# A change to a kernel

A Trainium2 kernel in raw Bass. Each change is traced through the code before it is run; then its result is given, and at the end why.

## The inputs

From the reference program:

~~~python
D_MODEL = 1024
BATCH = 1
SEQ = 256
DEPTH = 1
MOBA_HEAD_DIM = 64
MOBA_HEADS = (D_MODEL // 2) // MOBA_HEAD_DIM
MOBA_WIDTH = MOBA_HEADS * MOBA_HEAD_DIM
MOBA_BLOCK = 256
MOBA_TOPK = 3
Q_BLOCK = 128
GLA_HEADS = 4
GLA_VAL_DIM = (D_MODEL // 2) // GLA_HEADS
GLA_KEY_DIM = GLA_VAL_DIM // 2
GLA_VWIDTH = GLA_HEADS * GLA_VAL_DIM
GLA_KWIDTH = GLA_HEADS * GLA_KEY_DIM
GLA_GATE_RANK = 16
GLA_GATE_TAU = 16.0
GLA_CHUNK = 64
MIX_WIDTH = MOBA_WIDTH + GLA_VWIDTH
IN_COLS = 3 * MOBA_WIDTH + 2 * GLA_KWIDTH + 2 * GLA_VWIDTH + GLA_GATE_RANK
D_FF = 256 * ((8 * D_MODEL // 3 + 255) // 256)
CONV_WIDTH = 3
ROPE_THETA = 10000.0
EPS = 1e-6
CHUNK = 64
D_FF_2 = 2816
FFN_RES_WEIGHT = 0.5
ADA_SUBLAYERS = 3
ADA_WIDTH = ADA_SUBLAYERS * 3 * D_MODEL
MLA_HEADS = 8
MLA_Q_RANK = 256
MLA_KV_RANK = 128
MLA_NOPE = 64
MLA_ROPE = 32
MLA_V = 64
CA_HEADS = 8
CA_HEAD_DIM = 64
CA_LEFT_CHUNKS = 8
CA_BAND = CA_LEFT_CHUNKS + 1
MAX_REL_DIST = 256
CA_WIDTH = CA_HEADS * CA_HEAD_DIM
def setup_inputs(seed=0):
    out = dict(first_inputs(seed))
    for name, value in second_inputs(seed + 1).items():
        if name != "x":
            out[name + "_2"] = value
    return out
def setup_inputs(seed=0):
    import zlib
    import numpy as np
    out = dict(_drawn_inputs(seed))
    spreads = {}
    factors = {'attn_norm_g': 2.708,
     'b_gate': 3.076,
     'gla_norm_g': 6.217,
     'ffn_norm_g': 3.948,
     'conv_b': 3.994,
     'final_norm_g': 2.769,
     'mla_q_norm_2': 8.0,
     'mla_kv_norm_2': 3.218,
     'rel_bias_2': 4.312,
     'ffn2_norm_2': 3.782}
    for name, (base, spread) in spreads.items():
        noise = np.random.default_rng([zlib.crc32(name.encode()), seed]).standard_normal(out[name].shape)
        drawn = base * np.exp(spread * noise) if base else spread * noise
        out[name] = __import__('jax').numpy.asarray(drawn.astype(out[name].dtype))
    for name, factor in factors.items():
        out[name] = (out[name] * factor).astype(out[name].dtype)
    return out
~~~

## The kernel

This version passes the check below. Parts that the changes do not touch are left out, as marked.

~~~python
from contextlib import ExitStack
import numpy as np
import concourse.bass as bass
from concourse import mybir
P = 128
D = 1024
S = 256
KC = D // P
DFF = 2816
FT = DFF // P
HALF = 1024
NSLOT = 4
# ... lines 13 to 18 stand in the diff
C_OUT1 = C_IN1 + 12
C_UP = [C_OUT1 + 4, 0, 0]
C_DN = [C_UP[0] + FT, 0, 0]
C_UP[1] = C_DN[0] + FT // 2
C_DN[1] = C_UP[1] + FT
C_IN2 = C_DN[1] + FT // 2
C_UQ = C_IN2 + 6
C_UV = C_IN2 + 7
C_CAV = C_IN2 + 8
C_GATE = C_IN2 + 10
C_BR = C_IN2 + 18
C_OUT2 = C_BR + 4
C_UP[2] = C_OUT2 + 4
# ... lines 32 to 49 left out
def build(nc, w, ada_w, x_in, cols_in, tab_in, gmask_in, glr_in, gup_in, bias_in, c_in, pos_in, out):
# ... lines 51 to 57 left out
    with ExitStack() as ctx:
        sb = lambda name, shape, dt=F32: ctx.enter_context(nc.sbuf_tensor(name, shape, dt))
        sem = lambda name: ctx.enter_context(nc.semaphore(name))
        raw = sb("raw", [P, NSLOT, HALF])
        w_hi = sb("w_hi", [P, NSLOT, HALF], F32R)
        w_lo = sb("w_lo", [P, NSLOT, HALF], F32R)
        X = sb("X", [P, KC, S])
        xn = sb("xn", [P, KC, S])
        xh = sb("xh", [P, KC, S], F32R)
        xl = sb("xl", [P, KC, S], F32R)
        rstd = sb("rstd", [P, S])
        sd = sb("sd", [P, 2, S])
# ... lines 70 to 74 left out
        mod = sb("mod", [P, 3, 24])
        modA = sb("modA", [P, 3, KC])
# ... lines 77 to 98 left out
        b1 = phase([("qT", [P, 4, S], F32), ("kz", [P, 2, 4, S], F32), ("mv", [P, 2, 512], F32),
                    ("gv", [P, 2, 512], F32), ("gq", [P, 2, S], F32), ("gkz", [P, 2, 2, S], F32),
                    ("gr", [P, 4, S], F32), ("G", [P, 2, S], F32), ("E", [P, 2, 2, S], F32),
                    ("QL", [P, 2, 2, S], F32), ("KL", [P, 2, 2, 2, S], F32), ("AT0", [P, 4, S], F32),
                    ("AT1", [P, 4, P], F32), ("og", [P, 4, S], F32), ("qraw", [P, 2, 2 * S], F32),
                    ("rt", [P, 2, 2 * S], F32), ("glr", [P, S], F32), ("w_glr", [P, 128], F32),
# ... lines 105 to 115 left out
        ps = ctx.enter_context(nc.psum_tensor("ps", [P, 8, 512], F32))
        x_landed = [sem(f"x_landed{i}") for i in range(4)]
# ... lines 118 to 121 left out
        hi_ready, lo_ready, half_used = sem("hi_ready"), sem("lo_ready"), sem("half_used")
        bank_free = [sem("bank0_free"), sem("bank1_free")]
        mean_ready, consts_ready, pool_zero = sem("mean_ready"), sem("consts_ready"), sem("pool_zero")
        resid_done, sq_done, ss_done, sd_done, rstd_done, eps_mixed = map(
            sem, ("resid_done", "sq_done", "ss_done", "sd_done", "rstd_done", "eps_mixed"))
        xt_ready, xh_ready, xl_ready = map(sem, ("xt_ready", "xh_ready", "xl_ready"))
        own_act, own_dve, own_pool = sem("own_act"), sem("own_dve"), sem("own_pool")
        cv_base, cv_gate, cv_own, sg_done, av_done, ah_done, act_ready, down_full = map(
            sem, ("cv_base", "cv_gate", "cv_own", "sg_done", "av_done", "ah_done", "act_ready", "down_full"))
# ... lines 131 to 135 left out
        lv_d, lv_e, lv_q, lv_k, lv_full, lv_copied = map(sem, ("lv_d", "lv_e", "lv_q", "lv_k", "lv_full", "lv_copied"))
        go_full, go_sq, go_ss, go_sd, gr_silu, go_v, yg_hi, yg_ready = map(
            sem, ("go_full", "go_sq", "go_ss", "go_sd", "gr_silu", "go_v", "yg_hi", "yg_ready"))
# ... lines 139 to 142 left out
        pe_rot, pe_done, br_used, br_done, mh_ready, ml_ready, bm_ready = map(
            sem, ("pe_rot", "pe_done", "br_used", "br_done", "mh_ready", "ml_ready", "bm_ready"))
# ... lines 145 to 150 left out
        def over(ap, n):
            return ap.unsqueeze(1).to_broadcast([ap.shape[0], n, ap.shape[1]])
        def slot(h):
# ... lines 154 to 159 stand in the diff
            def mark(self, ins):
                ins.then_inc(self.s, 1)
                self.n += 1
            def wait(self):
                self.eng.wait_ge(self.s, self.n)
        def bank_use(c):
            other = [(d, 4 if d in (C_OUT1, C_OUT2) else FT // 2) for d in DOWN] + [(C_BR, 4)]
            return c - sum(n for d, n in other if c > d) + 4 * (c > C_UQ) + (c > C_UV)
# ... lines 168 to 170 left out
        def _(sp):
            def load(h, k):
                sp.dma_start(raw[:, k, :], w[h, :, :] if isinstance(h, int) else w[ds(h, 1), :, :].rearrange("a p n -> (a p) n")).then_inc(raw_landed[k], 16)
            for p in range(4):
                sp.dma_start(pair(X, p), x_in[:, 2 * p:2 * p + 2, :]).then_inc(x_landed[p], 16)
            for k in range(NSLOT):
                load(k, k)
            with sp.Fori(1, NHALF // NSLOT) as i:
                for k in range(NSLOT):
                    sp.wait_ge(lo_ready, i * NSLOT + (k - NSLOT + 1))
                    load(i * NSLOT + k, k)
            for h in range(NHALF // NSLOT * NSLOT, NHALF):
# ... lines 183 to 189 stand in the diff
        def _(pool):
            own = Own(pool, own_pool)
            for j, n in enumerate((D, 256, 128)):
# ... lines 193 to 196 left out
            own.mark(pool.memset(ident[:, :], 0.0))
            own.wait()
# ... lines 199 to 205 left out
            for l in range(LEVELS + 1):
# ... lines 207 to 211 left out
                for par in range(2):
                    ins = pool.tensor_tensor(b1["KL"][:, l % 2, par, :, :], b1["gkz"][:, par, :, :], b1["E"][:, l % 2, :, :], ALU.mult)
                ins.then_inc(lv_k, 1)
            def load_ada(n, k):
                src = ada_w[n, :, :] if isinstance(n, int) else ada_w[ds(n, 1), :, :].rearrange("a p n -> (a p) n")
                pool.dma_start(ada_raw[:, k, :], src).then_inc(ada_landed[k], 16)
# ... lines 218 to 246 left out
            pool.wait_ge(half_used, 2 * C_IN2)
# ... lines 248 to 252 left out
            for h in range(8):
                ins = pool.tensor_tensor(b2["bm"][:, h, :], b2["bm"][:, h, :], table("chunked", S), ALU.add)
            ins.then_inc(bm_ready, 1)
        @block.tensor
        def _(pe):
            def three(o, lh, ll, rh, rl, start, stop):
                pe.matmul(o, lh, rh, start=start, stop=False, skip_group_check=True)
                pe.matmul(o, lh, rl, start=False, stop=False, skip_group_check=True)
                return pe.matmul(o, ll, rh, start=False, stop=stop, skip_group_check=True)
            def keep_clock(bank, n):
                for _ in range(n):
                    pe.matmul(ps[:, bank, 0:3 * P], mean[:, 0, :], mean[:, :, :].rearrange("p a n -> p (a n)"), start=True, stop=True)
            def chunk(c, i=0, x_wait=None, tokens_out=False, halves=(0, 1), idle=0):
                ah, al = xh, xl
                u = bank_use(c)
                b = u % 2
                if halves[0] == 0 and not (isinstance(i, int) and u + 2 * i < 2):
                    pe.wait_ge(bank_free[b], u // 2 + i)
                keep_clock(b, idle)
                for half in halves:
                    h = 2 * c + half
# ... lines 274 to 282 stand in the diff
                            if tokens_out:
                                a = slice(f * P, f * P + P)
                                wcol = slice(k * 256, k * 256 + 256)
                                o = ps[:, b, f * 256:f * 256 + 256]
                                pe.matmul(o, ah[:, kc, a], w_hi[:, slot(h), wcol], start=first and f == 0, stop=False, skip_group_check=True)
                                pe.matmul(o, al[:, kc, a], w_hi[:, slot(h), wcol], start=False, stop=False, skip_group_check=True)
                                m = pe.matmul(o, ah[:, kc, a], w_lo[:, slot(h), wcol], start=False, stop=last, skip_group_check=True)
                            else:
                                wc = slice(k * 256 + f * P, k * 256 + f * P + P)
# ... lines 292 to 304 stand in the diff
                if g >= 2:
                    pe.wait_ge(at_y, g - 1)
                t4 = g % 4
                for hh in range(2):
                    h = 2 * t4 + hh
                    for (o, qs, n) in ((ps[:, a, hh * P:hh * P + P], 0, P), (ps[:, a + 1, hh * S:hh * S + S], P, S)):
                        m = pe.matmul(o, q[:, t4, qs:qs + P], kz[:, hh, t4, 0:n], start=True, stop=pe_q is None)
                        if pe_q is not None:
                            m = pe.matmul(o, pe_q[:, h // 4, qs:qs + P], pe_k[:, h % 4, 0:n], start=False, stop=True)
# ... lines 314 to 338 left out
            def level(l):
                if l <= LEVELS:
# ... lines 341 to 347 stand in the diff
                    bank = 2 + i
                    before = {0: n - 2, 1: n - 2}[i] if l <= LEVELS else (15 - 1 if i == 0 else 13)
# ... lines 350 to 356 stand in the diff
                chunk(c0 + 1)
                with pe.Fori(0, FT // 2 - 1) as i:
                    for v in range(2):
                        chunk(c0 + 2 + v, i=i)
            def down_half(h, rh, rl, i=0, start=False):
                pe.wait_ge(lo_ready, h + 1 + 4 * i)
                for ft in range(KC):
                    wc = slice(ft * P, ft * P + P)
                    m = three(ps[:, 4 + ft // 2, (ft % 2) * S:(ft % 2) * S + S], w_hi[:, slot(h), wc], w_lo[:, slot(h), wc],
# ... lines 366 to 375 stand in the diff
                for ft in range(KC):
                    wc = slice(ft * P, ft * P + P)
# ... lines 378 to 391 stand in the diff
                down_half(h0, act_hi[:, 0, :], act_lo[:, 0, :], start=True)
                down_half(h0 + 1, act_hi[:, 1, :], act_lo[:, 1, :])
# ... lines 394 to 397 left out
                pe.wait_ge(act_ready, FT * f + FT)
                for k in (18, 19):
# ... lines 400 to 409 stand in the diff
            m.then_inc(glr_done, 1)
            chunk(1)
            pe.wait_ge(glr_sb, 1)
            for ht in range(2):
                m = pe.matmul(ps[:, 3, ht * S:ht * S + S], b1["w_gup"][:, ht * P:ht * P + P], b1["glr"][:, :], start=ht == 0, stop=True, skip_group_check=True)
            m.then_inc(gup_done, 1)
            chunk(2)
            chunk(3)
# ... lines 418 to 437 left out
            for g in range(4):
# ... lines 439 to 445 left out
                else:
                    pe.wait_ge(lv_copied, 17)
# ... lines 448 to 463 left out
                                  start=True, stop=True).then_inc(go_ss, 1)
                att_o(g, b1["pt1"], b1["mv"])
                if g == 2:
                    level(8)
            pe.wait_ge(at_y, 4)
            for k in range(6):
                if k == 4:
                    pe.wait_ge(yg_ready, 1)
# ... lines 472 to 482 stand in the diff
            for j in range(3):
                m = pe.matmul(ps[:, 2, (j // 2) * S:(j // 2) * S + S], mean[:, 1 + j // 2, :], b2["latsq"][:, j, :],
                              start=j == 0, stop=j >= 1, skip_group_check=True)
            m.then_inc(lat_ss, 1)
            chunk(C_IN2 + 3)
            evacuated(pe, bank_use(C_IN2 + 1))
            pe.matmul(ps[:, 3, 0:S], table("perm32", P), b2["kpr"][:, :], start=True, stop=True).then_inc(pe_rot, 1)
            chunk(C_IN2 + 4)
# ... lines 491 to 494 left out
            for j in range(5):
                u = bank_use(C_UQ) + j
                pe.wait_ge(bank_free[u % 2], u // 2)
                for f in range(2):
                    o = ps[:, u % 2, f * S:f * S + S]
                    if j < 3:
                        wc = slice((2 * j + f) * P, (2 * j + f) * P + P)
                        three(o, w_hi[:, slot(h), wc], w_lo[:, slot(h), wc], b2["cqh"][:, 0, :], b2["cql"][:, 0, :], f == 0, False)
                        m = three(o, w_hi[:, slot(h + 1), wc], w_lo[:, slot(h + 1), wc], b2["cqh"][:, 1, :], b2["cql"][:, 1, :], False, True)
                    else:
                        s_ = slot(h + j - 3)
                        wc = slice(768 + f * P, 768 + f * P + P)
# ... lines 507 to 538 left out
            for c in range(8):
# ... lines 540 to 544 left out
                chunk(C_GATE + c, halves=(1,))
# ... lines 546 to 548 left out
                o2(g)
            for n in range(4):
# ... lines 551 to 557 stand in the diff
                    pe.wait_ge(br_used, 2 * (n - 1))
                for half in range(2):
                    h = 2 * c + half
                    pe.wait_ge(lo_ready, h + 1)
                    for k in range(2):
# ... lines 563 to 569 stand in the diff
                if k % 2 == 0:
                    pe.wait_ge(ml_ready, k // 2 + 1)
# ... lines 572 to 578 stand in the diff
            own = Own(act, own_act)
            f = nc.scalar.activation
# ... lines 581 to 585 left out
            act.dma_start(b1["gmask"][:, :, :], gmask_in).then_inc(gmask_landed, 16)
            def hi(c, i=0, halves=(0, 1)):
                for half in halves:
                    h = 2 * c + half
                    act.wait_ge(raw_landed[slot(h)], (i + (h // NSLOT + 1)) * 16)
                    if not (isinstance(i, int) and h + 4 * i < NSLOT):
# ... lines 592 to 622 stand in the diff
            def bank2(b):
                return ps[:, b, :].rearrange("p (a n) -> p a n", a=2)
# ... lines 625 to 635 left out
            def att_pt(g, pt):
                act.wait_ge(at_t, g + 1)
                f(pt[:, g % 2, 0:512], ps[:, 5 + 2 * (g % 2), :], ACT.Copy).then_inc(at_p0, 1)
            def att_yh(g, yh, k):
                act.wait_ge(at_o, g + 1)
                f(yh[:, k, :], ps[:, 4 + 2 * (g % 2), 256:512], ACT.Copy).then_inc(at_yh, 1)
# ... lines 642 to 644 left out
            def level_e(l):
                act.wait_ge(lv_d, l + 1)
                own.mark(f(b1["E"][:, l % 2, :, :], b1["E"][:, l % 2, :, :], ACT.Abs))
                own.wait()
                f(b1["E"][:, l % 2, :, :], b1["E"][:, l % 2, :, :], ACT.Exp, scale=-1.0 / 16).then_inc(lv_e, 1)
# ... lines 650 to 682 left out
            def ffn_up(fi, c0, ada=None):
                conv = fi == 0
                hi(c0 + 1)
                for j in range(2):
                    up_step(conv, fi, c0 + j, j)
                    if fi == 0 and j == 0:
                        gain_means()
                    if ada is not None:
                        ada_sum(ada, j)
                with act.Fori(0, FT // 2 - 1) as i:
                    for v in range(2):
                        up_step(conv, fi, c0 + 2 + v, 2 + v, i=i)
                        if ada is not None:
                            ada_sum(ada, 2 + v, i * 2)
# ... lines 697 to 756 left out
            for g in range(4):
# ... lines 758 to 765 left out
                if g == 3:
                    for j in range(2):
                        act.wait_ge(go_full, j + 1)
                        f(b1["og"][:, 2 * j:2 * j + 2, :], bank2(2 + j), ACT.Copy)
                        f(b1["g_sd"][:, 2 * j:2 * j + 2, :], bank2(2 + j), ACT.Square).then_inc(go_sq, 1)
                    for j in range(2):
                        act.wait_ge(go_ss, j + 1)
                        f(b1["g_sd"][:, 2 * j:2 * j + 2, :], bank2(2 + j), ACT.Sqrt, bias=epsc[:, 0:1]).then_inc(go_sd, 1)
# ... lines 774 to 783 left out
            for j in range(2):
                act.wait_ge(go_v, j + 1)
                f(b1["yh1"][:, 4 + 2 * j:6 + 2 * j, :], b1["og"][:, 2 * j:2 * j + 2, :], ACT.Copy).then_inc(yg_hi, 1)
# ... lines 787 to 790 left out
            squares(0)
            root(1)
            norm_hi(1)
            act.wait_ge(c_landed, 16)
# ... lines 795 to 808 stand in the diff
            b = full(C_IN2)
            f(b2["lat"][:, 0:2, :], bank2(b), ACT.Copy)
            f(b2["latsq"][:, 0:2, :], bank2(b), ACT.Square).then_inc(bank_free[b], 1)
            hi(C_IN2 + 2)
            b = full(C_IN2 + 1)
            f(b2["lat"][:, 2, :], ps[:, b, 0:S], ACT.Copy)
            f(b2["latsq"][:, 2, :], ps[:, b, 0:S], ACT.Square).then_inc(lat_sq, 1)
            f(b2["kpr"][:, :], ps[:, b, S:2 * S], ACT.Copy).then_inc(bank_free[b], 1)
            hi(C_IN2 + 3)
            b = full(C_IN2 + 2)
            f(b2["caq"][:, 0:2, :], bank2(b), ACT.Copy).then_inc(bank_free[b], 1)
            act.wait_ge(lat_ss, 1)
            f(b2["l_sd"][:, :, :], bank2(2), ACT.Sqrt, bias=epsc[:, 0:1]).then_inc(lat_sd, 1)
            hi(C_IN2 + 4)
            b = full(C_IN2 + 3)
            f(b2["caq"][:, 2:4, :], bank2(b), ACT.Copy).then_inc(bank_free[b], 1)
            act.wait_ge(lat_v, 1)
            f(b2["cqh"][:, :, :], b2["lat"][:, :, :], ACT.Copy).then_inc(lat_hi, 1)
# ... lines 827 to 847 left out
            for j in range(2):
# ... lines 849 to 853 left out
                f(b2["v2"][:, j, :], ps[:, b, :], ACT.Copy).then_inc(bank_free[b], 1)
# ... lines 855 to 859 left out
            for c in range(8):
# ... lines 861 to 868 left out
                f(b2["th"][:, 2 * c:2 * c + 2, :], bank2(b), ACT.Tanh, scale=0.5).then_inc(bank_free[b], 1)
            for c in range(4):
                hi(C_BR + c + 1)
            for p in range(4):
                act.wait_ge(br_done, p + 1)
                f(pair(xh, p), pair(xn, p), ACT.Copy).then_inc(mh_ready, 1)
                if p == 1:
# ... lines 876 to 887 stand in the diff
            own = Own(dve, own_dve)
            v = nc.vector
            def lo(c, i=0, halves=(0, 1)):
                for half in halves:
                    h = 2 * c + half
                    dve.wait_ge(hi_ready, h + 1 + 4 * i)
                    v.tensor_tensor(w_lo[:, slot(h), :], raw[:, slot(h), :], w_hi[:, slot(h), :].bitcast(F32), ALU.subtract).then_inc(lo_ready, 1)
            def rstd_of(n, k=0):
                dve.wait_ge(sd_done, n + 1)
                v.reciprocal(rstd[:, :], sd[:, k, :]).then_inc(rstd_done, 1)
                dve.wait_ge(rstd_done, n + 1)
            def norm_plain(n, m, gain):
# ... lines 900 to 915 stand in the diff
                    for k in (2 * p, 2 * p + 1):
                        ins = v.scalar_tensor_tensor(out=X[:, k, :], in0=X[:, k, :], scalar=col(gain, k), in1=rstd[:, :], op0=ALU.mult, op1=ALU.mult)
                    ins.then_inc(resid_done, 1)
            def norm_mod(n, m, sub, twice=False):
                if twice:
                    dve.wait_ge(ss_done, n + 2)
                    own.mark(v.tensor_scalar(sd[:, 1, :], ps[:, 2, 0:S], EPS, None, ALU.mult))
# ... lines 923 to 937 stand in the diff
                    v.scalar_tensor_tensor(out=X[:, k, :], in0=X[:, k, :], scalar=col("fin1_g", k), in1=rstd[:, :], op0=ALU.mult, op1=ALU.mult)
            def full(c):
                dve.wait_ge(half_used, 2 * c + 2)
                return bank_use(c) % 2
            def out_down(n, c0, gate=None, start=1):
                for c in range(start, 4):
                    lo(c0 + c)
# ... lines 945 to 964 stand in the diff
                c1, c2 = 6.28125, 0.0019340515136718750
                c3 = 2 * np.pi - c1 - c2
# ... lines 967 to 969 left out
                own.mark(v.tensor_copy(ang, pos[:, :]))
                own.wait()
                own.mark(v.tensor_scalar(ang, ang, col("freq"), None, ALU.mult))
                own.wait()
                for j, off in enumerate((0.0, 0.25)):
                    own.mark(v.tensor_scalar(kf, ang, float(1 / (2 * np.pi)), off, ALU.mult, ALU.add))
                    own.wait()
                    own.mark(v.tensor_scalar(kf, kf, magic, None, ALU.add))
                    own.wait()
                    own.mark(v.tensor_scalar(kf, kf, magic, None, ALU.subtract))
                    own.wait()
                    r = tr[:, j, :]
                    own.mark(v.scalar_tensor_tensor(out=r, in0=kf, scalar=-c1, in1=ang, op0=ALU.mult, op1=ALU.add))
                    own.wait()
                    own.mark(v.scalar_tensor_tensor(out=r, in0=kf, scalar=-c2, in1=r, op0=ALU.mult, op1=ALU.add))
                    own.wait()
                    own.mark(v.scalar_tensor_tensor(out=r, in0=kf, scalar=-float(c3), in1=r, op0=ALU.mult, op1=ALU.add))
                    own.wait()
                    if j:
                        own.mark(v.tensor_scalar(r, r, float(np.pi / 2), None, ALU.add))
                        own.wait()
                    ins = v.tensor_scalar(r, r, 3.1415925, -3.1415925, ALU.min, ALU.max)
                ins.then_inc(trig_red, 1)
            def rope(c):
# ... lines 994 to 999 left out
                two = lambda ap: ap.rearrange("p (a n) -> p a n", a=2)
# ... lines 1001 to 1006 left out
                else:
                    dve.wait_ge(pool_zero, 3)
                    for par in range(2):
                        a = slice(64 * par, 64 * par + 64)
                        ins = v.tensor_tensor(b1["kz"][a, par, 2 * (c - 4):2 * (c - 3), :], two(rt[a, 0, :]), two(rt[a, 1, :]), ALU.add)
                    ins.then_inc(rope_done, 1)
            def att_mask(g, sm, st, scale, mask):
# ... lines 1014 to 1023 left out
                own.wait()
                v.tensor_reduce(s[:, 0:2], s0, AX.X, ALU.max, negate=True)
                v.tensor_reduce(s[:, 2:4], s1, AX.X, ALU.max, negate=True).then_inc(at_m, 1)
            def att_norm(g, sm, st):
# ... lines 1028 to 1030 left out
                own.wait()
# ... lines 1032 to 1038 left out
            def att_y(g, yh, yl, k):
                dve.wait_ge(at_yh, g + 1)
                v.tensor_tensor(yl[:, k, :], ps[:, 4 + 2 * (g % 2), 256:512], yh[:, k, :].bitcast(F32), ALU.subtract).then_inc(at_y, 1)
            causal = lambda a, b: over(table("causal", S)[:, a:b], 2)
            chunked = lambda a, b: over(table("chunked", S)[:, a:b], 2)
            def level_d(l):
                if l >= 2:
                    dve.wait_ge(lv_k, l - 1)
                    dve.wait_ge(lv_q, l - 1)
                p = 1 << l
                G = b1["G"][:, :, :].rearrange("p a (m q) -> p (a m) q", q=2 * p)
                E = b1["E"][:, l % 2, :, :].rearrange("p a (m q) -> p (a m) q", q=2 * p)
                ref = G[:, :, p - 1:p].to_broadcast([P, 2 * S // (2 * p), 2 * p])
                v.tensor_tensor(E, G, ref, ALU.subtract).then_inc(lv_d, 1)
            def level_q(l):
# ... lines 1054 to 1060 stand in the diff
                    dve.wait_ge(gmask_landed, 16)
                for i in range(1 if l == LEVELS else 2):
                    n = 2 * l + i if l <= LEVELS else 2 * LEVELS + 1 + i
# ... lines 1064 to 1075 stand in the diff
                vv = j % 2
                n = FT * fi + j + 1 + 2 * i
                if conv:
                    dve.wait_ge(cv_base, n)
                    src = lambda t2, k: ps[:, b, t2 * S:t2 * S + S - k]
                    tap = lambda t2, k: cols[:, ds(i * 2 + (COL["conv_w"] + 44 * (2 - k) + j + FT * t2), 1)]
                    y = lambda t2, k: cv[:, vv, t2, k:S]
                    for t2 in range(2):
                        v.scalar_tensor_tensor(out=y(t2, 1), in0=src(t2, 1), scalar=tap(t2, 1), in1=y(t2, 1), op0=ALU.mult, op1=ALU.add).then_inc(cv_own, 1)
                    for t2 in range(2):
                        dve.wait_ge(cv_own, 3 * (j + 1) + 6 * i - 2 + t2)
                        ins = v.scalar_tensor_tensor(out=y(t2, 2), in0=src(t2, 2), scalar=tap(t2, 2), in1=y(t2, 2), op0=ALU.mult, op1=ALU.add)
# ... lines 1088 to 1091 left out
                    v.tensor_tensor(av[:, vv, :], sg[:, vv, :], cv[:, vv, 1, :], ALU.mult).then_inc(cv_own, 1)
                    lo(c + 2, i=i, halves=(1,))
                    dve.wait_ge(cv_own, 3 * (j + 1) + 6 * i)
                else:
# ... lines 1096 to 1098 left out
                    v.tensor_tensor(av[:, vv, :], sg[:, vv, :], ps[:, b, S:2 * S], ALU.mult).then_inc(bank_free[b], 1)
# ... lines 1100 to 1106 left out
            def ffn_up(fi, c0, residual=None):
                conv = fi == 0
                lo(c0 + 1)
                for j in range(2):
                    up_step(conv, fi, c0 + j, j)
                    if j == 0 and residual:
                        residual()
                with dve.Fori(0, FT // 2 - 1) as i:
                    for vv in range(2):
                        up_step(conv, fi, c0 + 2 + vv, 2 + vv, i=i)
# ... lines 1117 to 1147 left out
            own.mark(v.scalar_tensor_tensor(out=b1["E"][:, 0, :, :], in0=b1["QL"][:, 0, :, :], scalar=0.0, in1=b1["KL"][:, 0, 1, :, :],
                                            op0=ALU.min, op1=ALU.subtract))
# ... lines 1150 to 1205 left out
            for j in range(2):
# ... lines 1207 to 1214 left out
                for h in (2 * j, 2 * j + 1):
                    ins = v.scalar_tensor_tensor(out=b1["og"][:, h, :], in0=b1["og"][:, h, :], scalar=col("gla_g", h), in1=b1["g_sd"][:, h, :],
# ... lines 1217 to 1237 left out
            for j in range(3):
                ins = v.scalar_tensor_tensor(out=lat[:, j, :], in0=lat[:, j, :], scalar=col("q_g", j) if j < 2 else col("kv_g"),
# ... lines 1240 to 1250 left out
            for j in range(4):
                a = slice(32 * j, 32 * j + 32)
                ins = v.tensor_tensor(b2["kpz"][a, j, :], b2["rt2"][a, 0:S], b2["rt2"][a, S:2 * S], ALU.add)
# ... lines 1254 to 1261 left out
            two = lambda ap: ap.rearrange("p (a n) -> p a n", a=2)
# ... lines 1263 to 1265 left out
            v.tensor_tensor(b2["qpe"][:, :, :], two(b2["qpr"][:, :]), two(b2["rt2"][:, :]), ALU.add).then_inc(pe_done, 1)
# ... lines 1267 to 1287 left out
            def merge_lo(p):
                dve.wait_ge(mh_ready, p + 1)
                v.tensor_tensor(pair(xl, p), pair(xn, p), pair(xh, p).bitcast(F32), ALU.subtract).then_inc(ml_ready, 1)
            for n in range(4):
                c, br, cc = C_BR + n, n // 2, n % 2
                lo(c + 1)
                dve.wait_ge(half_used, 2 * c + 2)
                for f2 in range(2):
# ... lines 1296 to 1302 stand in the diff
                if n == 2:
                    merge_lo(0)
# ... lines 1305 to 1307 left out
            out_down(3, C_OUT2, gate=1)
            norm_mod(5, 4, 2)
            ffn_up(2, C_UP[2])
# ... lines 1311 to 1386 left out
def kernel(**inputs):
# ... lines 1388 to 1390 left out
    tab, gmask = _constants()
# ... lines 1392 to 1408 left out
~~~

## The check

Each version is built for the chip and then run in the instruction-level simulator with its race detector on. The run must end, and the outputs must be finite and agree with the reference within bounds. A version can fail by a data race, a semaphore race, a deadlock, NaN or inf, wrong values, a read of memory that it has not written, or a refusal by the build. The simulator fills memory that was never written with NaN and refuses most reads of bytes that still belong to an earlier tile.

## Change 1, to the kernel above

~~~diff
--- before.py
+++ after.py
@@ -13,6 +13,8 @@
 EPS = 1e-6
 NEG = -1e30
 IDLE = 6
+DONE = [(0, 2), (2, 2), (4, 2), (6, 1), (7, 1)]
+NEXT = [(0, 1), (1, 1), (2, 2), (4, 2), (6, 2)]
 LEVELS = 7
 NADA = 72
 C_IN1 = 0
@@ -154,6 +156,14 @@
             return h % NSLOT
         def pair(a, p):
             return a[:, 2 * p:2 * p + 2, :]
+        def tiles(a, k):
+            return a[:, k[0]:k[0] + k[1], :]
+        def later(a, l):
+            if l >= LEVELS:
+                return a
+            if len(a.shape) == 2:
+                return a.rearrange("p (m two q) -> p m two q", two=2, q=1 << l)[:, :, 1, :]
+            return a.rearrange("p h (m two q) -> p h m two q", two=2, q=1 << l)[:, :, :, 1, :]
         class Own:
             def __init__(self, eng, s):
                 self.eng, self.s, self.n = eng, s, 0
@@ -183,7 +193,7 @@
                 sp.wait_ge(lo_ready, h - NSLOT + 1)
                 load(h, slot(h))
             for p in range(4):
-                sp.wait_ge(resid_done, 21 + p)
+                sp.wait_ge(resid_done, 5 * len(DONE) + 1 + p)
                 sp.dma_start(out[:, 2 * p:2 * p + 2, :], pair(X, p)).then_inc(out_written, 16)
             sp.wait_ge(out_written, 64)
         @block.gpsimd
@@ -274,9 +284,8 @@
                     pe.wait_ge(lo_ready, h + 1 + 4 * i)
                     for k in range(4):
                         kc = 4 * half + k
-                        if x_wait is not None and kc % 2 == 0:
-                            s, n = x_wait
-                            pe.wait_ge(s, n + kc // 2 + 1)
+                        if x_wait is not None and kc in [k0 for k0, _ in NEXT]:
+                            pe.wait_ge(xl_ready, x_wait + 1 + [k0 for k0, _ in NEXT].index(kc))
                         for f in range(2):
                             first = half == 0 and k == 0
                             last = half == 1 and k == 3
@@ -292,13 +301,13 @@
                                 m = three(ps[:, b, f * 256:f * 256 + 256], w_hi[:, slot(h), wc], w_lo[:, slot(h), wc],
                                           ah[:, kc, :], al[:, kc, :], first and f == 0, last)
                     m.then_inc(half_used, 1)
-            def norm_pair(n, p, bank=2, gain=False):
+            def norm_part(n, j, bank=2, gain=False):
                 if not gain:
-                    pe.wait_ge(sq_done, 4 * (n - (n > 2)) + p + 1)
-                for k in (2 * p, 2 * p + 1):
+                    pe.wait_ge(sq_done, len(DONE) * (n - (n > 2)) + j + 1)
+                for k in range(DONE[j][0], sum(DONE[j])):
                     m = pe.matmul(ps[:, bank, 0:S], gmean[:, k, :] if gain else mean[:, 0, :], xn[:, k, :],
                                   start=k == 0, stop=k == KC - 1, skip_group_check=True)
-                if p == 3:
+                if j == len(DONE) - 1:
                     m.then_inc(ss_done, 1)
             def att_s(g, q, kz, pe_q=None, pe_k=None):
                 a = 4 + 2 * (g % 2)
@@ -341,7 +350,8 @@
                     pe.wait_ge(lv_q, l + 1)
                     pe.wait_ge(lv_k, l + 1)
                 K = (lambda par, ht, a: b1["KL"][:, l % 2, par, ht, a]) if l <= LEVELS else (lambda par, ht, a: b1["gkz"][:, par, ht, a])
-                Q = (lambda ht, a: b1["QL"][:, l % 2, ht, a]) if l <= LEVELS else (lambda ht, a: b1["gq"][:, ht, a])
+                Q = (lambda ht, a: later(b1["QL"][:, l % 2, ht, a], l)) if l <= LEVELS else (lambda ht, a: b1["gq"][:, ht, a])
+                w = P // 2 if l < LEVELS else P
                 lo_, hi_ = slice(0, P), slice(P, S)
                 for i, (ks, qs) in enumerate([(lo_, hi_)] if l == LEVELS else [(lo_, lo_), (hi_, hi_)]):
                     n = (2 * l + i if l < LEVELS else 2 * LEVELS + (0 if l == LEVELS else 1 + i))
@@ -350,7 +360,7 @@
                     if before >= 0:
                         pe.wait_ge(lv_copied, before + 1)
                     for h in range(4):
-                        m = pe.matmul(ps[:, bank, h * P:h * P + P], K(h % 2, h // 2, ks), Q(h // 2, qs), start=True, stop=True)
+                        m = pe.matmul(ps[:, bank, h * w:h * w + w], K(h % 2, h // 2, ks), Q(h // 2, qs), start=True, stop=True)
                     m.then_inc(lv_full, 1)
             def ffn_up(f, c0, x_wait):
                 chunk(c0, x_wait=x_wait, idle=IDLE)
@@ -366,10 +376,10 @@
                               rh, rl, start and ft % 2 == 0, False)
                 m.then_inc(half_used, 1)
             def down_last(h, ah, al, k0, n):
-                def norm_part(p):
-                    norm_pair(n, p)
+                def part(j):
+                    norm_part(n, j)
                     if n == 2:
-                        norm_pair(3, p, bank=3, gain=True)
+                        norm_part(3, j, bank=3, gain=True)
                 if n == 2:
                     pe.wait_ge(gmean_ready, 1)
                 pe.wait_ge(lo_ready, h + 2)
@@ -378,14 +388,14 @@
                     for k in range(2):
                         m = three(ps[:, 4 + ft // 2, (ft % 2) * S:(ft % 2) * S + S], w_hi[:, slot(h + k), wc], w_lo[:, slot(h + k), wc],
                                   ah[:, k0 + k, :], al[:, k0 + k, :], False, k == 1)
-                    if ft in (1, 3, 5):
+                    if ft in (1, 3, 5, 6):
                         m.then_inc(down_full, 1)
                     if ft == KC - 1:
                         m.then_inc(half_used, 2)
                     if ft in (5, 6):
-                        norm_part(ft - 5)
-                norm_part(2)
-                norm_part(3)
+                        part(ft - 5)
+                for j in (2, 3, 4):
+                    part(j)
             def ffn_down(f, c0, n):
                 h0 = 2 * c0
                 pe.wait_ge(act_ready, FT * f + FT - 4)
@@ -400,10 +410,10 @@
                     down_half(h0 + k, act_hi[:, k, :], act_lo[:, k, :])
                 down_last(h0 + 20, act_hi, act_lo, 20, n)
             pe.wait_ge(mean_ready, 1)
-            keep_clock(0, 2 * IDLE)
-            for p in range(4):
-                norm_pair(0, p)
-            chunk(0, x_wait=(xl_ready, 0), idle=IDLE)
+            keep_clock(0, IDLE)
+            for j in range(len(DONE)):
+                norm_part(0, j)
+            chunk(0, x_wait=0, idle=IDLE)
             pe.wait_ge(aux_landed, 32)
             for kc in range(KC):
                 m = pe.matmul(ps[0:16, 3, 0:S], b1["w_glr"][:, kc * 16:kc * 16 + 16], xn[:, kc, :], start=kc == 0, stop=kc == KC - 1)
@@ -472,11 +482,11 @@
                 down_half(2 * C_OUT1 + k, b1["yh1"][:, k, :], b1["yl1"][:, k, :], start=k == 0)
             pe.wait_ge(yg_ready, 2)
             down_last(2 * C_OUT1 + 6, b1["yh1"], b1["yl1"], 6, 1)
-            ffn_up(0, C_UP[0], (xl_ready, 4))
+            ffn_up(0, C_UP[0], 1 * len(NEXT))
             ffn_down(0, C_DN[0], 2)
-            ffn_up(1, C_UP[1], (xl_ready, 8))
+            ffn_up(1, C_UP[1], 2 * len(NEXT))
             ffn_down(1, C_DN[1], 4)
-            chunk(C_IN2, x_wait=(xl_ready, 12), idle=IDLE)
+            chunk(C_IN2, x_wait=3 * len(NEXT), idle=IDLE)
             chunk(C_IN2 + 1)
             chunk(C_IN2 + 2)
             pe.wait_ge(lat_sq, 1)
@@ -551,7 +561,7 @@
                 br, c = n // 2, C_BR + n
                 if n % 2 == 0:
                     pe.wait_ge(at_y, 8 + 4 * br)
-                if n == 0:
+                if n == 1:
                     evacuated(pe, bank_use(C_GATE + 6))
                     evacuated(pe, bank_use(C_GATE + 7))
                 if n >= 2:
@@ -563,7 +573,7 @@
                         for f in range(4):
                             wc = slice(k * 512 + f * P, k * 512 + f * P + P)
                             kk = 4 * br + 2 * half + k
-                            m = three(ps[:, 2 * (n % 2) + f // 2, (f % 2) * S:(f % 2) * S + S], w_hi[:, slot(h), wc], w_lo[:, slot(h), wc],
+                            m = three(ps[:, 2 * ((n + 1) % 2) + f // 2, (f % 2) * S:(f % 2) * S + S], w_hi[:, slot(h), wc], w_lo[:, slot(h), wc],
                                       b2["yh2"][:, kk, :], b2["yl2"][:, kk, :], half == 0 and k == 0 and f % 2 == 0, half == 1 and k == 1)
                     m.then_inc(half_used, 1)
             for k in range(6):
@@ -572,7 +582,7 @@
                 down_half(2 * C_OUT2 + k, xh[:, k, :], xl[:, k, :], start=k == 0)
             pe.wait_ge(ml_ready, 4)
             down_last(2 * C_OUT2 + 6, xh, xl, 6, 5)
-            ffn_up(2, C_UP[2], (xl_ready, 16))
+            ffn_up(2, C_UP[2], 4 * len(NEXT))
             ffn_down(2, C_DN[2], 6)
         @block.scalar
         def _(act):
@@ -592,31 +602,31 @@
                         act.wait_ge(half_used, h - NSLOT + 1 + 4 * i)
                     f(w_hi[:, slot(h), :], raw[:, slot(h), :], ACT.Copy).then_inc(hi_ready, 1)
             def squares(resid):
-                for p in range(4):
+                for j, k in enumerate(DONE):
                     if resid is None:
-                        act.wait_ge(x_landed[p], 16)
+                        act.wait_ge(x_landed[k[0] // 2], 16)
                     else:
-                        act.wait_ge(resid_done, resid + p + 1)
-                    f(pair(xn, p), pair(X, p), ACT.Square).then_inc(sq_done, 1)
+                        act.wait_ge(resid_done, resid * len(DONE) + j + 1)
+                    f(tiles(xn, k), tiles(X, k), ACT.Square).then_inc(sq_done, 1)
                 act.wait_ge(consts_ready, 1)
                 f(epsc[:, 2:3], epsc[:, 0:1], ACT.Sqrt)
             def root(n):
                 act.wait_ge(ss_done, n + 1)
                 f(sd[:, 0, :], ps[:, 2, 0:S], ACT.Sqrt, bias=epsc[:, 0:1]).then_inc(sd_done, 1)
             def norm_hi(m):
-                for p in range(4):
-                    act.wait_ge(xt_ready, 4 * m + p + 1)
-                    f(pair(xh, p), pair(xn, p), ACT.Copy).then_inc(xh_ready, 1)
+                for j, k in enumerate(NEXT):
+                    act.wait_ge(xt_ready, len(NEXT) * m + j + 1)
+                    f(tiles(xh, k), tiles(xn, k), ACT.Copy).then_inc(xh_ready, 1)
             def norm_mod_hi(m, sub):
                 act.wait_ge(mod_ready, 1 if sub == 0 else 2)
-                for p in range(4):
-                    act.wait_ge(xt_ready, 4 * m + p + 1)
-                    if p:
-                        for k in (2 * p, 2 * p + 1):
-                            ins = f(xn[:, k, :], xn[:, k, :], ACT.Identity, scale=modA[:, sub, k:k + 1], bias=mod[:, sub, k:k + 1])
+                for j, k in enumerate(NEXT):
+                    act.wait_ge(xt_ready, len(NEXT) * m + j + 1)
+                    if j > 1:
+                        for kk in range(k[0], sum(k)):
+                            ins = f(xn[:, kk, :], xn[:, kk, :], ACT.Identity, scale=modA[:, sub, kk:kk + 1], bias=mod[:, sub, kk:kk + 1])
                         own.mark(ins)
                         own.wait()
-                    f(pair(xh, p), pair(xn, p), ACT.Copy).then_inc(xh_ready, 1)
+                    f(tiles(xh, k), tiles(xn, k), ACT.Copy).then_inc(xh_ready, 1)
             def full(c):
                 act.wait_ge(half_used, 2 * c + 2)
                 return bank_use(c) % 2
@@ -795,14 +805,14 @@
             f(cact[:, :], cact[:, :], ACT.Silu).then_inc(cact_ready, 1)
             ffn_up(0, C_UP[0], ada=0)
             ffn_down(C_DN[0], ada=0)
-            squares(4)
+            squares(1)
             act.wait_ge(eps_mixed, 1)
             f(sd[:, 1, :], sd[:, 1, :], ACT.Sqrt, bias=epsc[:, 1:2]).then_inc(sd_done, 1)
             root(2)
             norm_mod_hi(2, 0)
             ffn_up(1, C_UP[1], ada=NADA // 2)
             ffn_down(C_DN[1], ada=NADA // 2)
-            squares(8)
+            squares(2)
             root(4)
             norm_mod_hi(3, 1)
             hi(C_IN2 + 1)
@@ -876,12 +886,12 @@
                     hi(C_OUT2 + 1)
             for c in range(1, 4):
                 hi(C_OUT2 + c + 1)
-            squares(12)
+            squares(3)
             root(5)
             norm_mod_hi(4, 2)
             ffn_up(2, C_UP[2])
             ffn_down(C_DN[2], last=True)
-            squares(16)
+            squares(4)
             root(6)
         @block.vector
         def _(dve):
@@ -900,16 +910,17 @@
                 rstd_of(n)
                 if n == 0:
                     dve.wait_ge(cols_landed, 16)
-                for p in range(4):
-                    for k in (2 * p, 2 * p + 1):
+                for j, (k0, n_) in enumerate(NEXT):
+                    for k in range(k0, k0 + n_):
                         ins = v.scalar_tensor_tensor(out=xn[:, k, :], in0=X[:, k, :], scalar=col(gain, k), in1=rstd[:, :], op0=ALU.mult, op1=ALU.mult)
                     ins.then_inc(xt_ready, 1)
-                    if p:
-                        norm_lo(m, p - 1)
-                norm_lo(m, 3)
-            def norm_lo(m, p):
-                dve.wait_ge(xh_ready, 4 * m + p + 1)
-                v.tensor_tensor(pair(xl, p), pair(xn, p), pair(xh, p).bitcast(F32), ALU.subtract).then_inc(xl_ready, 1)
+                    if j:
+                        norm_lo(m, j - 1)
+                norm_lo(m, len(NEXT) - 1)
+            def norm_lo(m, j):
+                dve.wait_ge(xh_ready, len(NEXT) * m + j + 1)
+                k = NEXT[j]
+                v.tensor_tensor(tiles(xl, k), tiles(xn, k), tiles(xh, k).bitcast(F32), ALU.subtract).then_inc(xl_ready, 1)
             def norm_in_place(n, gain):
                 rstd_of(n)
                 for p in range(4):
@@ -923,15 +934,15 @@
                     own.wait()
                     v.tensor_tensor(sd[:, 1, :], ps[:, 3, 0:S], sd[:, 1, :], ALU.add).then_inc(eps_mixed, 1)
                 rstd_of(n, 1 if twice else 0)
-                own.mark(v.tensor_tensor(pair(xn, 0), pair(X, 0), over(rstd[:, :], 2), ALU.mult))
-                own.wait()
                 for k in range(2):
-                    ins = v.tensor_scalar(xn[:, k, :], xn[:, k, :], modA[:, sub, k:k + 1], mod[:, sub, k:k + 1], ALU.mult, ALU.add)
-                ins.then_inc(xt_ready, 1)
-                for p in range(1, 4):
-                    v.tensor_tensor(pair(xn, p), pair(X, p), over(rstd[:, :], 2), ALU.mult).then_inc(xt_ready, 1)
-                    norm_lo(m, p - 1)
-                norm_lo(m, 3)
+                    own.mark(v.tensor_tensor(xn[:, k, :], X[:, k, :], rstd[:, :], ALU.mult))
+                    own.wait()
+                    v.tensor_scalar(xn[:, k, :], xn[:, k, :], modA[:, sub, k:k + 1], mod[:, sub, k:k + 1], ALU.mult, ALU.add).then_inc(xt_ready, 1)
+                norm_lo(m, 0)
+                for j in range(2, len(NEXT)):
+                    v.tensor_tensor(tiles(xn, NEXT[j]), tiles(X, NEXT[j]), over(rstd[:, :], 2), ALU.mult).then_inc(xt_ready, 1)
+                    norm_lo(m, j - 1)
+                norm_lo(m, len(NEXT) - 1)
             def fin1_residual():
                 rstd_of(3)
                 for k in range(KC):
@@ -945,20 +956,21 @@
                 lo(c0 + 4)
                 add_down(n, c0 + 4, gate)
             def add_down(n, c_end, gate):
-                for p in range(4):
-                    if p < 3:
-                        dve.wait_ge(down_full, 3 * n + p + 1)
+                for j, (k0, n_) in enumerate(DONE):
+                    if j < len(DONE) - 1:
+                        dve.wait_ge(down_full, (len(DONE) - 1) * n + j + 1)
                     else:
                         dve.wait_ge(half_used, 2 * c_end)
-                    ins = add_pair(4 + p, p) if gate is None else gated_pair(4 + p, p, gate)
+                    for k in range(k0, k0 + n_):
+                        src = ps[:, 4 + k // 2, (k % 2) * S:(k % 2) * S + S]
+                        if gate is not None:
+                            ins = v.scalar_tensor_tensor(out=X[:, k, :], in0=src, scalar=mod[:, gate, 16 + k:17 + k], in1=X[:, k, :],
+                                                         op0=ALU.mult, op1=ALU.add)
+                        elif n_ == 1:
+                            ins = v.tensor_tensor(X[:, k, :], src, X[:, k, :], ALU.add)
+                    if gate is None and n_ == 2:
+                        ins = v.tensor_tensor(tiles(X, (k0, 2)), ps[:, 4 + k0 // 2, :].rearrange("p (a n) -> p a n", a=2), tiles(X, (k0, 2)), ALU.add)
                     ins.then_inc(resid_done, 1)
-            def add_pair(b, p):
-                return v.tensor_tensor(pair(X, p), ps[:, b, :].rearrange("p (a n) -> p a n", a=2), pair(X, p), ALU.add)
-            def gated_pair(b, p, gate):
-                for k in (2 * p, 2 * p + 1):
-                    ins = v.scalar_tensor_tensor(out=X[:, k, :], in0=ps[:, b, (k % 2) * S:(k % 2) * S + S], scalar=mod[:, gate, 16 + k:17 + k],
-                                                 in1=X[:, k, :], op0=ALU.mult, op1=ALU.add)
-                return ins
             def rope_trig():
                 tr, pos = b1["trig"], b1["posi"]
                 magic = 12582912.0
@@ -1054,7 +1066,8 @@
                 dve.wait_ge(lv_e, l + 1)
                 if l >= 2:
                     dve.wait_ge(lv_full, 2 * (l - 1))
-                v.tensor_tensor(b1["QL"][:, l % 2, :, :], b1["gq"][:, :, :], b1["E"][:, l % 2, :, :], ALU.mult).then_inc(lv_q, 1)
+                v.tensor_tensor(later(b1["QL"][:, l % 2, :, :], l), later(b1["gq"][:, :, :], l), later(b1["E"][:, l % 2, :, :], l),
+                                ALU.mult).then_inc(lv_q, 1)
             def level_copy(l):
                 if l == 0:
                     dve.wait_ge(pool_zero, 5)
@@ -1064,12 +1077,17 @@
                     dve.wait_ge(lv_full, n + 1)
                     if n >= 2:
                         dve.wait_ge(lv_copied, n - 1)
-                    src = ps[:, 2 + i, :].rearrange("p (h n) -> p h n", h=4)
+                    w = P // 2 if l < LEVELS else P
+                    src = ps[:, 2 + i, 0:4 * w].rearrange("p (h n) -> p h n", h=4)
                     if l == LEVELS:
                         v.tensor_copy(b1["AT0"][:, :, P:S], src).then_inc(lv_copied, 1)
                     else:
                         dst = b1["AT0"][:, :, 0:P] if i == 0 else b1["AT1"][:, :, :]
-                        v.copy_predicated(dst, over(b1["gmask"][:, l if l < LEVELS else LEVELS, :], 4), src).then_inc(lv_copied, 1)
+                        mask = over(b1["gmask"][:, min(l, LEVELS), :], 4)
+                        if l < LEVELS:
+                            dst, mask = later(dst, l), later(mask, l)
+                            src = src.rearrange("p h (m q) -> p h m q", q=1 << l)
+                        v.copy_predicated(dst, mask, src).then_inc(lv_copied, 1)
             def up_step(conv, fi, c, j, i=0):
                 u = bank_use(c)
                 b = u % 2
@@ -1296,7 +1314,7 @@
                     k = 4 * cc + 2 * f2
                     th = b2["th"][:, 8 * br + k:8 * br + k + 2, :]
                     dst = xn[:, k:k + 2, :] if br == 0 else b2["caz"][:, cc, 2 * f2:2 * f2 + 2, :]
-                    v.scalar_tensor_tensor(out=dst, in0=th, scalar=1.0, in1=two(ps[:, 2 * cc + f2, :]), op0=ALU.add, op1=ALU.mult).then_inc(br_used, 1)
+                    v.scalar_tensor_tensor(out=dst, in0=th, scalar=1.0, in1=two(ps[:, 2 * (1 - cc) + f2, :]), op0=ALU.add, op1=ALU.mult).then_inc(br_used, 1)
                     if br == 1:
                         dve.wait_ge(br_used, 2 * n + f2 + 1)
                         v.tensor_tensor(xn[:, k:k + 2, :], xn[:, k:k + 2, :], dst, ALU.add).then_inc(br_done, 1)
~~~

### Trace

1. The hunks in order.
 - `DONE`, `NEXT`: five parts each, replacing four pairs of X, xn, xh and xl tiles.
 - `tiles`, `later`: view helpers.
 - sp: `resid_done` threshold for the output.
 - `chunk`: `x_wait` becomes a base count on `xl_ready`.
 - `norm_part`: `sq_done` counts; banks 2 and 3.
 - `level`: Q is half width for l < 7, `w` is 64; banks 2 and 3.
 - `down_last`: a fourth `down_full` at ft 6; banks 4 to 7.
 - Start of PE: `keep_clock` with IDLE; `ffn_up` and `C_IN2` bases.
 - Branch matmuls: banks swapped between even and odd n; the `evacuated` wait moves from n=0 to n=1.
 - ACT: `squares`, `norm_hi`, `norm_mod_hi` and the `squares` arguments.
 - DVE: `norm_plain`, `norm_lo`, `norm_mod`, `add_down`, `level_q`, `level_copy` and the branch read bank.

2. `sq_done` and `resid_done`. `squares` runs with None, 0, 1, 2, 3, 4 and adds 5 each time. PE waits `len(DONE) * (n - (n > 2)) + j + 1` for n = 0, 1, 2, 4, 5, 6, with bases 0, 5, 10, 15, 20, 25. These match. `squares(1)` waits 6 to 10, which is the second `add_down`. After five `add_down` calls the count is 25. `norm_in_place` still works in pairs and adds 4, so sp waits 26 to 29. On x, `x_landed[k[0] // 2]` gives 0, 1, 2, 3, 3, and part (7,1) lies in pair 3. The counts agree.

3. `xt_ready`, `xh_ready`, `xl_ready`. `norm_plain` adds 5 to `xt_ready`. `norm_mod` adds one for k=0, one for k=1, then j = 2, 3, 4, which is also 5. Its `norm_lo` order is 0, 1, 2, 3, 4. ACT applies scale and bias for `if j > 1`, so tiles 0 and 1 are modulated by DVE only and tiles 2 to 7 by ACT only. In `chunk`, kc = 0, 1, 2, 4, 6 wait base + 1 to base + 5; kc=3 is covered by the wait at 2, kc=5 by 4 and kc=7 by 6. Bases are 0, 5, 10, 15, 20 for m = 0 to 4. `x_wait=0` survives because the test is `is not None`. Could DVE stall? Its `norm_lo(m, 0)` needs `xh_ready` 5m+1, which needs only the first `xt_ready`. There is no cycle.

4. In-place modulation on DVE. The multiply into `xn[:, k, :]` is marked and followed by `own.wait()` before `tensor_scalar` reads it. The Trainium skill's VectorE page says a DVE read after write needs such a wait; it is present for each k.

5. Half-width levels. At l=0, `later` on [P,128] gives [P,64,1]; at l=3 it gives [P,8,8]; at l=6 it gives [P,1,64]. Each is 64 queries, and the output is `h * 64 : h * 64 + 64`, 256 columns in all. DVE writes the same later half of QL: on [P,2,256] at l=3 the view is [P,2,16,8], and PE's slice `lo_` or `hi_` picks the matching halves. Are unwritten QL elements read? At l=7 `later` returns the whole tile and DVE writes it whole; level 8 uses `gq`. No.

6. `level_copy` reads `0:4*w`, views it [P,4,m,q], and writes `later(dst, l)` under `later(mask, l)`. All three have the same shape with three free dimensions. The mask for level l can be true only for queries in the upper half of each 2q block if `gmask` is the usual level mask; the lines that build it are left out. Level 7 still copies AT0's right half whole, and level 8 uses mask 7 at full width. One open point is the matmul's 3-D moving operand against a 2-D output. The counts agree (64), and no printed line refuses it.

7. Branch banks. n=0 now writes banks 2 and 3, n=1 banks 0 and 1, n=2 banks 2 and 3, n=3 banks 0 and 1. DVE reads `2 * (1 - cc) + f2`: cc=0 gives 2 and 3, cc=1 gives 0 and 1. n=2 waits `br_used` 2, both reads of n=0; n=3 waits 4. Gate chunks 6 and 7 fill banks 0 and 1, first overwritten at n=1, where both `evacuated` waits now stand. Do n=3's reads of banks 0 and 1 precede `chunk(C_UP[2])`, whose `keep_clock` writes before the `xl_ready` wait? `pe.wait_ge(ml_ready, 4)` comes earlier and depends on `br_done` 4, issued after `br_used` of n=3. That closes it. Earlier readers of banks 2 and 3 are partly in left-out lines; the printed `lat_ss` and `pe_rot` uses feed the attention that `at_y` 8 already covers.

8. `down_full`. PE increments at ft 1, 3, 5, 6, so 4 per call; DVE waits `(len(DONE) - 1) * n + j + 1`, that is 4n+1 to 4n+4, then `half_used` for j=4. The counts agree. The banks need checking: tile k lies in `ps[:, 4 + k // 2, ...]`, so tiles 6 and 7 are both in bank 7, columns 0:256 and 256:512. Previously DVE read bank 7 only after `half_used`, with all of ft 7 done; increments at 1, 3 and 5 are bank ends. The new one at 6 falls in the middle of a bank.

9. Does anything hold PE's ft=7 writes back from DVE's j=3 read? PE after ft=6: `m.then_inc(down_full, 1)`, then `part(1)`, which waits `sq_done` 5i+2. That needs ACT's square of tiles 2 and 3, hence DVE's j=1 only. PE then issues six matmuls into bank 7, columns 256:512. DVE goes on from j=1 to j=2, whose `down_full` was given at ft=5, then to j=3 on 4n+4, and reads bank 7, columns 0:256. Nothing makes PE wait for `resid_done` part 4 before ft=7; `part(3)` comes only after it. Nothing makes DVE wait for ft=7. The accesses are unordered, and in time they meet: ACT's square of part 1 runs while DVE does j=2, so ft=7 starts about when j=3 does.

10. The bytes are disjoint, so values stay right. The Trainium skill's PSUM page says TensorE writing and VectorE reading one bank and quadrant at once raises `PSUM_COLLISION`, disjoint columns included, and that ordering must be by bank and quadrant. Both accesses span all 128 partitions. This occurs in every `down_last`, first at `C_OUT1`.

11. `add_down` itself: for `gate is None` and n_=1, tiles 6 and 7 are added singly; for n_=2 one paired add is issued; gated tiles go one by one. Every part increments `resid_done` on its last instruction. No further fault.

12. Weighing: the counts, the bank swap and the half-width levels close. The one fault found is bank 7 between the ft=7 matmuls and DVE's add of tile 6, unordered in all five down projections and likely to overlap. The forecast is a PSUM bank conflict reported as a data race; the remaining doubt is whether the detector works by bank or only by bytes.

Verdict before the run: it fails with a data race (chance of passing: 42 in 100).

### Result

The version failed with a data race.

~~~text
PsumBankConflict: PSUM bank conflict (core 0): DVE READ(ps) and the earlier PE WRITE(ps) both use PSUM bank 7, partitions 0-31, and nothing orders them: the earlier instruction is PE instruction #940 and engine DVE is only synchronized with PE instructions through #932.
Prior Instruction I-1374 :  PE Matmult out=[dt.float32@ps_set+3840:[[4096, 128], [1, 256]]] in=[dt.float32r@yh1_set+1792:[[2048, 128], [1, 256]], dt.float32r@w_lo_set+3968:[[4096, 128], [1, 128]]] start_tensor_calc=False stop_tensor_calc=True tile_size=(128, 128) tile_position=(0, 0)  update:S[half_used]+=2
Current Instruction I-6184 : DVE TensorTensor wait:S[down_full]>=4 out=[dt.float32@X_set+1536:[[2048, 128], [1, 256]]] in=[dt.float32@ps_set+3584:[[4096, 128], [1, 256]], dt.float32@X_set+1536:[[2048, 128], [1, 256]]] op=AluOpType.add  update:S[resid_done]++1
~~~

## Trying a fix

Steps 8 to 10 found this: the read waiting `down_full` >=4 is the add of tile 6, and PE #940, which adds 2 to `half_used`, is the ft=7 write, both in bank 7. Tile 6's add must wait for `half_used`, leaving three `down_full` increments per call.

~~~diff
--- before.py
+++ after.py
@@ -389,5 +389,5 @@
                         m = three(ps[:, 4 + ft // 2, (ft % 2) * S:(ft % 2) * S + S], w_hi[:, slot(h + k), wc], w_lo[:, slot(h + k), wc],
                                   ah[:, k0 + k, :], al[:, k0 + k, :], False, k == 1)
-                    if ft in (1, 3, 5, 6):
+                    if ft in (1, 3, 5):
                         m.then_inc(down_full, 1)
                     if ft == KC - 1:
@@ -958,6 +958,6 @@
             def add_down(n, c_end, gate):
                 for j, (k0, n_) in enumerate(DONE):
-                    if j < len(DONE) - 1:
-                        dve.wait_ge(down_full, (len(DONE) - 1) * n + j + 1)
+                    if j < 3:
+                        dve.wait_ge(down_full, 3 * n + j + 1)
                     else:
                         dve.wait_ge(half_used, 2 * c_end)
~~~

Both bank 7 reads now follow the last ft=7 matmul, and `down_full` counts 3n+1 to 3n+3 on both sides in all five calls. `part(1)` before ft=7 needs only the adds of banks 4 and 5, so no cycle arises. `DONE` keeps five parts, so `resid_done` and `sq_done` stand. The remaining risk is a later hidden fault, mainly the swapped branch banks, whose earlier users are partly in left-out lines. Chance of passing: 85 in 100.

The patched version passed the check.

The run confirms that waiting for `half_used` before tile 6's add closes the bank 7 fault; the patched version was not run on a chip. It cures the fault and gives up the overlap of that add with `ft` 7; the five parts of `DONE` stay. All five down projections share the two patched places, so no other place needs mending. The pass shows no further fault, but no hunk was tested alone.

## Why change 1 failed

The rule is that of the Trainium skill's PSUM page: TensorE and VectorE accesses must be ordered by bank and quadrant, not by bytes. The original kernel kept it by signalling only at `ft` 1, 3 and 5, each the end of a bank, and by reading bank 7 after `half_used`.

On hardware such an overlap also tends to corrupt the read, even at disjoint columns. Actual overlap in time: not run, but likely.

The trace in hindsight. The forecast was right, by the real cause. Steps 8 to 10 decided it, and their account of the missing order holds. Step 10's "The bytes are disjoint, so values stay right" is false for the chip, where a colliding read mostly gets wrong data even at disjoint columns. Recounting gives `sq_done` bases 0 to 25, `resid_done` 26 to 29 and, before the patch, `down_full` 4n+1 to 4n+4, all as traced.

Step 9's timing, "ft=7 starts about when j=3 does", was an estimate; the message shows only missing order. Step 6 leaned on left-out `gmask` lines, and step 7 on partly left-out readers of banks 2 and 3. The result settles the doubt in step 12: the detector works by bank. The patched version keeps the half-width levels and the branch swap, so the check accepted them together, including the 3-D moving operand that step 6 left open. The trace named no second fault, and the passing run showed none.

To carry over. When a per-bank completion signal is split into finer per-tile signals, check whether the producer still writes another tile in the same PSUM bank and quadrants after the new signal, with nothing that makes it wait for the reader; disjoint columns do not make the access safe.
